# A change to a kernel

A Trainium2 kernel in Tile. Each change is traced through the code before it is run; then its result is given, and at the end why.

## The inputs

From the reference program:

~~~python
D_MODEL = 1024
BATCH = 1
SEQ = 512
DEPTH = 1
GRID_W = 64
CTX_LEN = 256
EPS = 1e-6
MLA_HEADS = 8
MLA_NOPE = 64
MLA_ROPE = 32
MLA_V_HEAD = 64
MLA_Q_LORA = 384
MLA_KV_LORA = 256
MLA_WIDTH = MLA_HEADS * MLA_V_HEAD
MLA_SCALE = (MLA_NOPE + MLA_ROPE) ** -0.5
ROPE_AXIS_DIM = MLA_ROPE // 2
ROPE_THETA = 10000.0
Q_BLOCK = 128
GLA_HEADS = 4
GLA_HEAD_K = 128
GLA_HEAD_V = 128
GLA_KEY = GLA_HEADS * GLA_HEAD_K
GLA_VALUE = GLA_HEADS * GLA_HEAD_V
GLA_QSCALE = GLA_HEAD_K ** -0.5
GATE_RANK = 16
GATE_NORM = 16.0
GLA_CHUNK = 64
D_FF = 2816
CONV_W = 3
IN_SPLITS = (MLA_Q_LORA, MLA_KV_LORA, MLA_ROPE, GLA_KEY, GLA_KEY, GLA_VALUE, GLA_VALUE, 2 * GATE_RANK, 2 * D_MODEL)
IN_COLS = sum(IN_SPLITS)
kernel_name = "hybrid_mla_gla_convglu_dit"
_drawn_inputs = setup_inputs
def setup_inputs(seed: int = 0) -> dict:
    key = jax.random.key(seed)
    ks = jax.random.split(key, 24)
    f32 = jnp.float32
    def normal(k, shape, s=1.0):
        return s * jax.random.normal(k, shape, f32)
    def dense(k, shape, fan_in, gain=1.0):
        return normal(k, shape, gain * fan_in ** -0.5)
    def norm_gain(k, shape):
        return 1.0 + normal(k, shape, 0.05)
    return {
        "x": normal(ks[0], (BATCH, SEQ, D_MODEL)),
        "c": normal(ks[1], (BATCH, D_MODEL)),
        "ctx": normal(ks[2], (BATCH, CTX_LEN, D_MODEL)),
        "c_ctx": normal(ks[3], (D_MODEL,)),
        "w_ada": dense(ks[4], (DEPTH, D_MODEL, 6 * D_MODEL), D_MODEL, 0.5),
        "b_ada": normal(ks[5], (DEPTH, 6 * D_MODEL), 0.01),
        "norm1_g": norm_gain(ks[6], (DEPTH, D_MODEL)),
        "w_in": dense(ks[7], (DEPTH, D_MODEL, IN_COLS), D_MODEL),
        "q_norm_g": norm_gain(ks[8], (DEPTH, MLA_Q_LORA)),
        "w_uq": dense(ks[9], (DEPTH, MLA_Q_LORA, MLA_HEADS * (MLA_NOPE + MLA_ROPE)), MLA_Q_LORA),
        "kv_norm_g": norm_gain(ks[10], (DEPTH, MLA_KV_LORA)),
        "w_ukv": dense(ks[11], (DEPTH, MLA_KV_LORA, MLA_HEADS * (MLA_NOPE + MLA_V_HEAD)), MLA_KV_LORA),
        "gla_w_decay": dense(ks[12], (DEPTH, 2, GATE_RANK, GLA_KEY), GATE_RANK),
        "gla_b_decay": normal(ks[13], (DEPTH, 2, GLA_KEY), 0.1),
        "gla_norm_g": norm_gain(ks[14], (DEPTH, GLA_HEAD_V)),
        "w_br_mla": dense(ks[15], (DEPTH, MLA_WIDTH, D_MODEL), MLA_WIDTH),
        "w_br_gla": dense(ks[16], (DEPTH, GLA_VALUE, D_MODEL), GLA_VALUE),
        "w_out": dense(ks[17], (DEPTH, D_MODEL, D_MODEL), D_MODEL),
        "norm2_g": norm_gain(ks[18], (DEPTH, D_MODEL)),
        "w_up": dense(ks[19], (DEPTH, D_MODEL, 2 * D_FF), D_MODEL),
        "conv_w": dense(ks[20], (DEPTH, CONV_W, CONV_W, D_FF), CONV_W * CONV_W),
        "conv_b": normal(ks[21], (DEPTH, D_FF), 0.01),
        "w_down": dense(ks[22], (DEPTH, D_FF, D_MODEL), D_FF),
        "final_g": norm_gain(ks[23], (D_MODEL,)),
    }
def setup_inputs(seed=0):
    import zlib
    import numpy as np
    out = dict(_drawn_inputs(seed))
    spreads = {}
    factors = {'ctx': 3.775,
     'c_ctx': 3.183,
     'b_ada': 5.415,
     'norm1_g': 4.866,
     'q_norm_g': 8.0,
     'w_uq': 4.111,
     'kv_norm_g': 8.0,
     'gla_w_decay': 3.211,
     'gla_b_decay': 8.0,
     'gla_norm_g': 8.0,
     'norm2_g': 3.533,
     'conv_b': 43.178}
    for name, (base, spread) in spreads.items():
        noise = np.random.default_rng([zlib.crc32(name.encode()), seed]).standard_normal(out[name].shape)
        drawn = base * np.exp(spread * noise) if base else spread * noise
        out[name] = jnp.asarray(drawn.astype(out[name].dtype))
    for name, factor in factors.items():
        out[name] = (out[name] * factor).astype(out[name].dtype)
    return out
~~~

## The kernel

This version passes the check below. Parts that the changes do not touch are left out, as marked.

~~~python
from contextlib import ExitStack
import numpy as np
import concourse.bass as bass
import concourse.tile as tile
from concourse import mybir
from concourse._compat import with_exitstack
F32 = mybir.dt.float32
F32R = mybir.dt.float32r
I32 = mybir.dt.int32
AF = mybir.ActivationFunctionType
ALU = mybir.AluOpType
AX = mybir.AxisListType
T = 512
# ... lines 14 to 16 left out
NH = 8
# ... lines 18 to 23 left out
ATT_SCALE = 96.0 ** -0.5
# ... lines 25 to 36 left out
def _constants():
    k = {}
    i = np.arange(128)
    ident = np.eye(128, dtype=np.float32)
    twice_diag = np.ones((128, 128), np.float32) + ident
    below = ((i[:, None] % 64) < i[None, :64]).astype(np.float32)
    sel = np.zeros((128, 4), np.float32)
    for n in range(4):
        sel[n::32, n] = 1.0
    t = np.arange(T)
    inv = (np.float32(10000.0) ** (-np.arange(0, 16, 2, dtype=np.float32) / np.float32(16))).astype(np.float32)
    ar = (t // 64).astype(np.float32)[:, None] * inv
# ... lines 49 to 58 stand in the diff
NCONST = 128 * 2 + 64 + 4
@with_exitstack
def block_kernel(ctx: ExitStack, tc: tile.TileContext, p, out):
    nc = tc.nc
    pinned, behind = set(), {}
    class Engine:
        def __init__(self, name, eng):
            self.name, self.eng = name, eng
        def __getattr__(self, op):
            fn = getattr(self.eng, op)
            def call(*args, **kw):
                if self.name in behind:
# ... lines 71 to 75 left out
    V, A, G, PE, SY = (Engine("V", nc.vector), Engine("A", nc.scalar), Engine("G", nc.gpsimd),
                       Engine("PE", nc.tensor), Engine("SY", nc.sync))
    cnt = [0]
    def tl(pool, shape, dt, tag, bufs=None):
        cnt[0] += 1
        kw = {} if bufs is None else {"bufs": bufs}
        return pool.tile(shape, dt, name=f"{tag}_{cnt[0]}", tag=tag, **kw)
    cpool = ctx.enter_context(tc.tile_pool(name="cpool", bufs=1))
    small = ctx.enter_context(tc.tile_pool(name="small", bufs=2))
    s4 = ctx.enter_context(tc.tile_pool(name="s4", bufs=30))
# ... lines 86 to 92 left out
    def S4(shape, dt=F32R):
        return tl(s4, shape, dt, "s4")
    def S4f():
        return S4([128, 1024], F32)
    def sm(n, tag, bufs=2):
        return tl(small, [128, n], F32, tag, bufs)
# ... lines 99 to 102 left out
    def f(ap):
        return ap.bitcast(F32)
    def tt(eng, out_, a, b, op):
        return eng.tensor_tensor(out=out_, in0=a, in1=b, op=op)
    def sub(eng, out_, a, b):
        eng.tensor_tensor(out=out_, in0=a, in1=b, op=ALU.subtract)
    def split(hi, lo, src, eng=None):
        A.copy(hi, src)
        sub(eng or G, lo, src, f(hi))
    def mm3(o, sh, sl, mh, ml, first, last):
        PE.matmul(o, lhsT=sh, rhs=mh, start=first, stop=False)
        PE.matmul(o, lhsT=sh, rhs=ml, start=False, stop=False)
        return PE.matmul(o, lhsT=sl, rhs=mh, start=False, stop=last)
# ... lines 116 to 119 left out
    def grp(ap, a):
        return ap.rearrange("p (a b) -> p a b", a=a)
# ... lines 122 to 125 left out
    def rstd(ss, n, inv_n):
        v, r, t = sm(n, f"rv{n}"), sm(n, f"rr{n}"), sm(n, f"rt{n}")
        V.tensor_scalar(out=v, in0=ss, scalar1=inv_n, scalar2=EPS, op0=ALU.mult, op1=ALU.add)
        V.tensor_scalar(out=r.bitcast(I32), in0=v.bitcast(I32), scalar1=-0.5, scalar2=1597463007.0,
                        op0=ALU.mult, op1=ALU.add)
        V.tensor_scalar(out=v, in0=v, scalar1=-0.5, scalar2=None, op0=ALU.mult)
        for _ in range(3):
# ... lines 133 to 140 left out
    def rstd_exp(ss, n, inv_n, v=None):
        r, t = sm(n, f"rr{n}"), sm(n, f"rt{n}")
        if v is None:
            v = sm(n, f"rv{n}")
            V.tensor_scalar(out=v, in0=ss, scalar1=-0.5 * inv_n, scalar2=-0.5 * EPS, op0=ALU.mult, op1=ALU.add)
        A.activation(r, v, AF.Ln, scale=-2.0)
        A.activation(r, r, AF.Exp, scale=-0.5)
# ... lines 148 to 161 left out
    def load_cols(w, c0, n=128, k0=0, k1=KT):
        r = raw_tile()
        load[0] = SY.dma_start(out=k3(r, k1 - k0, n), in_=w[:, k0:k1, c0:c0 + n])
        return r
    def split_w(r, n=1024, eng=None):
        h, l = whl()
        split(h[:, 0:n], l[:, 0:n], r[:, 0:n], eng)
        return h, l
    cst = tl(cpool, [128, NCONST], F32, "cst")
# ... lines 171 to 189 left out
    def mod_part(c0, acc, tile_):
        for k0 in (0, 4):
            r3 = k3(tile_(), 4, 256)
            SY.dma_start(out=r3, in_=w_ada[:, k0:k0 + 4, c0:c0 + 256])
            for k in range(4):
                c_ = csilu[:, k0 + k:k0 + k + 1]
                if k0 + k == 0:
                    V.tensor_scalar(out=acc, in0=r3[:, k, :], scalar1=c_, scalar2=None, op0=ALU.mult)
                else:
                    V.scalar_tensor_tensor(out=acc, in0=r3[:, k, :], scalar=c_, in1=acc, op0=ALU.mult, op1=ALU.add)
        return acc
    def mod_steps(c0, acc, tile_):
        r_ = [k3(tile_(), 4, 256) for _ in range(2)]
        for i in range(2):
            load[0] = SY.dma_start(out=r_[i], in_=w_ada[:, 4 * i:4 * i + 4, c0:c0 + 256])
# ... lines 205 to 225 left out
    def mp_tile():
        return sm(256, "mp", 2)
# ... lines 228 to 235 left out
    def mod_begin(tile_, acc=None):
        begun.append(mod_part(3072 + len(begun) * 256, mp_tile() if acc is None else acc, tile_))
# ... lines 238 to 241 left out
    hTh = [S4([128, 2, 512]) for _ in range(4)]
    hTl = [S4([128, 2, 512]) for _ in range(4)]
# ... lines 244 to 250 left out
    def proj(w, ps, tokens=lat, n=512):
        wh, wl = k3(w[0], 8, 128), k3(w[1], 8, 128)
        for k in range(KT):
            h_, l_ = tokens(k)
            last = mm3(ps[:, 0:n], wh[:, k, :], wl[:, k, :], h_, l_, k == 0, k == 7)
        return last
    LF = S4([128, 1024])
    lfs = LF[:, 0:768]
    wst = S4([128, 1024])
    oT = [None] * 4
    masks = S4f()
    cstat2, filler = masks[:, 0:512], masks[:, 512:1024]
    cstat = [grp(cstat2[:, 256 * i:256 * i + 256], KT) for i in range(2)]
    with tc.tile_pool(name="e1", bufs=1) as e1:
        def EK(n=768, dt=F32):
# ... lines 266 to 272 stand in the diff
        V.memset(cstat2, 0.0)
        V.memset(filler, 1.0)
        G.memset(f(wst), 0.0)
        def load_rows(eng, name, k):
            src = p[name]
            if name == "c_ctx":
                src = src.rearrange("(a b) -> a b", b=128)
            elif name == "gla_b_decay":
                src = src[0].rearrange("x (a b) -> (x a) b", b=128)
            else:
                src = src.rearrange("x (a b) -> (x a) b", b=128)
            r0 = ROW0[name]
            eng.dma_start(out=pk[r0:r0 + k, :] if r0 < NROW1 else pk2[r0 - NROW1:r0 - NROW1 + k, :], in_=src)
        ada, wraw, wj, xs, wq_raw, wkv_raw = {}, {}, {}, {}, [], []
        def load_ada(j):
            ada[j] = S4([128, 8, 128], F32), k3(raw_tile(), 8, 128)
            for i in range(2):
                SY.dma_start(out=ada[j][i], in_=w_ada[:, :, i * 1024 + j * 128:i * 1024 + j * 128 + 128])
        def load_w(j):
            wraw[j] = EK()
            SY.dma_start(out=wraw[j][:, 0:640], in_=w_in[:, j, CQ:CQ + 640])
        def load_x(t):
            xs[t] = S4([128, 1024], F32)
            src = p["x"][0, t * 128:(t + 1) * 128, :] if t < 4 else p["ctx"][0, (t - 4) * 128:(t - 3) * 128, :]
            SY.dma_start(out=xs[t], in_=src)
        def load_wq(k):
            wq_raw.append(EK())
            SY.dma_start(out=wq_raw[k], in_=w_uq[:, k, :])
        def load_wkv(k):
            wkv_raw.append(raw_tile())
            SY.dma_start(out=wkv_raw[k], in_=w_ukv[:, k, :])
        kvw = [[S4([128, 4, 256]) for _ in range(2)] for _ in range(2)]
        wpair = []
        def split_latents(j, parts=(0, 1)):
            r = wraw[j]
            if j % 2 == 0 and 0 in parts:
                wpair[:] = whl()
            wj[j] = [w[:, j % 2 * 384:j % 2 * 384 + 384] for w in wpair]
            both = (([kvw[j // 4][i][:, j % 4, :] for i in range(2)], r[:, 384:640]), (wj[j], r[:, 0:384]))
            for i in parts:
                (h_, l_), w = both[i]
                if len(parts) == 1 and i == 1:
                    V.tensor_copy(h_, w)
                    sub(G, l_, w, f(h_))
                else:
                    split(h_, l_, w)
        wqh, wql = [], []
# ... lines 320 to 331 stand in the diff
                wkv[s] = (S4([128, 1024]), S4([128, 1024])) if s else whl()
            r4 = wkv_raw[k].rearrange("p (h s d) -> p h s d", h=8, s=2)[:, :, s, :]
            hv, lv = [grp(w[:, k * 512:(k + 1) * 512], 8) for w in wkv[s]]
            A.copy(hv, r4)
            sub(G, lv, r4, f(hv))
        def load_misc():
            src = k3(raw_tile(), 8, 128)
            SY.dma_start(out=src[:, :, 0:32], in_=w_in[:, :, CKR:CKR + 32])
            for x in range(2):
                SY.dma_start(out=src[:, :, 64 + 32 * x:80 + 32 * x], in_=w_in[:, :, CLOW + 16 * x:CLOW + 16 * x + 16])
            return src
        def split_misc(src):
            mh, ml_ = S4([128, 8, 128]), S4([128, 8, 128])
            sw_i = src[:, :, 0:32].rearrange("p k (a s d) -> p k a s d", a=2, s=2)
            sw_o = src[:, :, 32:64].rearrange("p k (a s d) -> p k a s d", a=2, s=2)
            lo_o = src[:, :, 64:128].rearrange("p k (x u d) -> p k x u d", x=2, u=2)
# ... lines 348 to 350 left out
            split(mh, ml_, src, V)
            return mh, ml_
        mr = []
        def misc_copy():
            mr.append(S4f())
            for d in range(2):
                A.copy(mr[0][64 * d:64 * d + 32, 0:512], mps[0][64 + 32 * d:96 + 32 * d, :])
        def misc_parts():
            for d in range(2):
                rw = slice(64 * d, 64 * d + 32)
                G.tensor_copy(lfs[rw, 0:512], mr[0][rw, 0:512])
                sub(G, lfs[64 * d + 32:64 * d + 64, 0:512], mr[0][rw, 0:512], f(lfs[rw, 0:512]))
        def decay_weights():
            r, wd2 = S4f(), S4([128, 2, 512])
            for d in range(2):
                SY.dma_start(out=r[64 * d:64 * d + 16, 0:512], in_=p["gla_w_decay"][0, d])
            for d in range(2):
                yield
                rw = slice(64 * d, 64 * d + 16)
                G.tensor_copy(wd2[rw, 0, :], r[rw, 0:512])
                yield
                sub(G, wd2[rw, 1, :], r[rw, 0:512], f(wd2[rw, 0, :]))
                for n in range(3):
                    SY.dma_start(out=f(wst)[64 * d + 16 * n:64 * d + 16 * n + 16, 512 * d:512 * d + 512],
                                 in_=f(wd2)[rw, n % 2, :])
        junk = tl(e1, [128, 1024], mybir.dt.bfloat16, "ph", 2)
        def squared(t0):
            ss = sm(2, "ssx2")
            for t in range(2):
                A.activation(junk, xs[t0 + t], AF.Square, accum_out=ss[:, t:t + 1])
# ... lines 381 to 386 left out
        two, single = [p2(), p2()], [pb() for _ in range(4)]
        accK, accQ, accR, mp = *two, single[0], single[3]
# ... lines 389 to 408 left out
        def columns(j, ctx_, t0, n):
            tps[0] += not ctx_
            tp = (mp if j < 6 else single[2])[:, j % 2 * 256:j % 2 * 256 + 256] if ctx_ else single[1 + tps[0] % 2]
# ... lines 412 to 414 left out
        def modulated(j, ctx_, t0, n, tp):
            ht = EP()
            A.activation(ht[:, 0:128 * n], tp[:, 0:128 * n], AF.Identity, scale=scc[:, j, ctx_:ctx_ + 1],
                         bias=shc[:, j, ctx_:ctx_ + 1])
            h_, l_ = cxt(j) if ctx_ else lat(j, t0 * 128, n * 128)
            V.tensor_copy(h_, ht[:, 0:128 * n])
            sub(V, l_, ht[:, 0:128 * n], f(h_))
        def kv_w(j, k):
            return [kvw[j // 4][i][:, j % 4, k * 128:(k + 1) * 128] for i in range(2)]
        def kv_latents(j, a, b):
            h_, l_ = lat(j, a, b - a)
            for k in range(2):
                mm3(kb_[k][:, a:b], *kv_w(j, k), h_, l_, j == 0 and a == 0, j == 7)
        def q_latents(j, a, b, k0=0, k1=3):
            h_, l_ = lat(j, a, b - a)
            for k in range(k0, k1):
                ws = slice(k * 128, (k + 1) * 128)
                mm3(qb_[k][:, a:b], wj[j][0][:, ws], wj[j][1][:, ws], h_, l_, j == 0 and a == 0, j == 7)
        def fill(ps, n, width=256):
            for _ in range(n):
                mm(ps[:, 0:width], filler[:, 0:128], filler[:, 0:width])
        pinned |= {"PE", "V", "A", "G", "SY"}
        for name, k in ROWS[0:4]:
            load_rows(A, name, k)
        SY.dma_start(out=cst[:, 0:132], in_=p["consts"][:, 0:132])
# ... lines 440 to 449 left out
        ps_ = single[1]
# ... lines 451 to 454 left out
        se, sc_ = sm(16, "se", 1), sm(16, "sc_", 1)
        A.activation(se, cc, AF.Exp, scale=-1.0)
        V.tensor_scalar(out=se, in0=se, scalar1=1.0, scalar2=None, op0=ALU.add)
# ... lines 458 to 461 left out
        G.tensor_copy(cstat[1][:, :, 2:4], cstat[0][:, :, 0:2])
        ss = squared(0)
        PE.transpose(single[2][:, 0:NROW1], pk[0:NROW1, :], ident[0:NROW1, 0:NROW1])
        fill(accK, 1)
        V.tensor_copy(pcol[:, 16:NROW1], single[2][:, 16:NROW1])
# ... lines 467 to 502 left out
        def extra_loads(j):
            if j == 1:
                for name, k in ROWS[4:]:
                    load_rows(G, name, k)
                for (dst, a, b) in ((pw[:, 0, :], 0, 128), (pw[0:70, 1, :], 128, 198)):
                    G.dma_start(out=dst, in_=p["conv_w"][0].rearrange("a b (c d) -> (a b c) d", d=128)[a:b])
                load_ada(4)
                load_w(4)
            elif j == 2:
                load_ada(5)
                load_w(5)
                load_x(4)
                load_x(5)
                SY.dma_start(out=cst[:, 132:NCONST], in_=p["consts"][:, 132:NCONST])
            elif j == 3:
                load_ada(6)
                load_w(6)
                load_ada(7)
                load_w(7)
# ... lines 522 to 530 stand in the diff
                    load_wkv(k)
        def context(a, b):
            tp = [columns(kt, 1, 0, 2) for kt in range(a, b)]
            for kt in range(a, b):
                modulated(kt, 1, 0, 2, tp[kt - a])
        mraw_, ssc = [], sm(2, "ssx2")
        for j in range(1, 8):
            n = j + 1
            if n < 8:
                tp = columns(n, 0, 0, 4)
                rows = modulation(n)
            if j in (5, 6):
# ... lines 543 to 546 left out
            if j == 5:
                ps_ = single[2 - tps[0] % 2]
# ... lines 549 to 564 left out
            if j in (3, 4):
                A.activation(junk, xs[j + 1], AF.Square, accum_out=ssc[:, j - 3:j - 2])
            if j == 3:
                for _ in range(2):
                    cTh.append(S4([128, 4, 256]))
                    cTl.append(S4([128, 4, 256]))
# ... lines 571 to 574 left out
        pinned.discard("SY")
        def spread(ps, r_, n):
            for t in range(n):
                mm(ps[:, t * 128:(t + 1) * 128], r_[:, t:t + 1].broadcast_to([128, 128]), ident)
# ... lines 579 to 584 left out
        kvLh, kvLl, kvC = S4([128, 2, 512]), S4([128, 2, 512]), S4([128, 4, 256])
# ... lines 586 to 593 left out
        def misc(i, k0=0, k1=KT):
            tokens, n = ((lat, 512), (cxt, 256))[i]
            for k in range(k0, k1):
                h_, l_ = tokens(k)
                mm3(mps[i], mwh[:, k, :], mwl[:, k, :], h_, l_, k == 0, k == 7)
        def misc_out(i):
            n = (512, 256)[i]
            for d in range(2):
                src = mps[i][64 + 32 * d:96 + 32 * d, :]
                hi = lfs[64 * d:64 * d + 32, 512 * i:512 * i + n]
                A.copy(hi, src)
                sub(V, lfs[64 * d + 32:64 * d + 64, 512 * i:512 * i + n], src, f(hi))
        VV = [S4([128, 1024]) for _ in range(6)]
        kps, turn = [None], [1]
# ... lines 608 to 630 stand in the diff
            for (a, b, n) in ((0, 512, 0), (512, 768, 1)):
                for k in range(2):
                    ws = slice(k * 512 + pr * 128, k * 512 + (pr + 1) * 128)
                    mh, ml = kvl(k)[n]
                    mm3(kp[:, a:b], wkv[0][0][:, ws], wkv[0][1][:, ws], mh, ml, k == 0, k == 1)
        def key_parts(i):
            kp = kps[0][64 * i:64 * i + 64, 0:768]
            A.copy(kTh[i][0:64, :], kp)
            sub(V, kTl[i][0:64, :], kp, f(kTh[i][0:64, :]))
        def values(t, ps):
            for k in range(2):
                sh, sl = kvl(k, t)
                mm3(ps, sh, sl, *[w[:, k * 512:(k + 1) * 512] for w in wkv[1]], k == 0, k == 1)
        def values_out(t, ps):
            v4 = VV[t].rearrange("p (r b d) -> p r b d", r=4, b=4)
            p4 = ps.rearrange("p (r i d) -> p r i d", r=4, i=2)
            A.copy(v4[:, :, 0::3, :], p4)
            sub(V, v4[:, :, 1:3, :], p4, f(v4[:, :, 0::3, :]))
        q2s, P, open_, exped_ = {}, {h: [] for h in range(NH)}, [], []
        def scores(h, n):
            i, q2 = h % 2, q2s[h]
            cs = slice(n * 128, (n + 1) * 128)
            sp = wide()
            for (a, b) in ((0, 512), (512, 768)):
                mm3(sp[:, a:b], q2[:, 0, cs], q2[:, 1, cs], kTh[i][:, a:b], kTl[i][:, a:b], True, True)
            mx, rs = sm(1, "mx", 4), sm(1, "rs", 4)
# ... lines 657 to 670 stand in the diff
        def heads_out(h, po):
            i, pr = h % 2, h // 2
            if i == 0:
                oT[pr] = S4([128, 2, 512])
            rw, ro = slice(64 * i, 64 * i + 64), slice(64 - 64 * i, 128 - 64 * i)
            hi, lo = oT[pr][rw, 0, :], oT[pr][rw, 1, :]
            A.copy(hi, po[rw, :])
            sub(V, lo, po[rw, :], f(hi))
            tt(V, lo, po[ro, :], f(lo), ALU.add)
        def turned(h, s):
            half, kk = divmod(s, 3)
            tp = single[s % 2]
# ... lines 683 to 686 left out
            ph, pl = tl(e1, [128, 512], F32R, "ph", 2), tl(e1, [128, 512], F32R, "pl", 2)
            A.copy(ph, tp)
            sub(V, pl, tp, f(ph))
# ... lines 690 to 700 left out
        def gla_v_load(i):
            graw.append(S4f())
            SY.dma_start(out=k3(graw[i], 2, 512), in_=w_in[:, 2 * i:2 * i + 2, CGV:CGV + 512])
        def gla_v_split(k):
            if k % 2 == 0:
                whl_[:] = whl()
            wv.append([w[:, k % 2 * 512:k % 2 * 512 + 512] for w in whl_])
            split(*wv[k], graw[k // 2][:, k % 2 * 512:k % 2 * 512 + 512])
        whl_ = []
        def gla_v(t, k0=0, k1=KT):
            if k0 == 0:
                if t % 2 == 0:
                    glav.append(S4([128, 2, 512], F32))
                gps[t] = two[1 - t // 2][:, t % 2 * 512:t % 2 * 512 + 512] if t < 4 else pb()
            for k in range(k0, k1):
                sh, sl = tok(k, t)
                glv[0] = mm3(gps[t], sh, sl, *wv[k], k == 0, k == 7)
            if k1 == KT:
                A.copy(glav[t // 2][:, t % 2, :], gps[t])
        def between(h, s):
            n = ((0, 1, 2, None, 3, None), (None, 0, 1, 2, 3, None))[h % 2][s]
            even = h % 2 == 0
            if h + 2 < NH and even and s == 5:
                key_parts(1)
# ... lines 725 to 741 stand in the diff
            if h == 2:
                next(dw, None)
            if h == 4 and s > 1:
                gla_v_load(s - 2)
            for k in range(KT):
                if (h, s) == gla_steps[k]:
                    gla_v_split(k)
            if (h, s) == (1, 2):
                pinned.add("G")
                misc_parts()
                pinned.discard("G")
            if h == 0 and s < 2:
                values(4 + s, single[3])
                values_out(4 + s, single[3])
            if (h, s) == (6, 5):
                begun.append(mp_tile())
                m0.append(mod_steps(3072, begun[0], raw_tile))
                next(m0[0])
                behind["SY"] = load[0]
            if h == 7:
# ... lines 762 to 768 stand in the diff
        qA, qB, qC = S4([128, 2, 512]), S4([128, 2, 512]), S4([128, 2, 512])
        qch = [qA[:, 0, :], qA[:, 1, :], qC[:, 0, :]]
        qcl = [qB[:, 0, :], qB[:, 1, :], qC[:, 1, :]]
        sums = single[3]
        mps[0], mps[1] = single[2], sums[:, 0:256]
        vk = sm(4, "rv4")
        vq = sm(6, "rv6")
        def q_latent(k):
            g_ = col("q_norm_g", k)
            A.activation(qch[k], qb_[k], AF.Copy, scale=g_)
            V.scalar_tensor_tensor(out=qcl[k], in0=qb_[k], scalar=g_, in1=f(qch[k]), op0=ALU.mult, op1=ALU.subtract)
        def ctx_latents(a, b):
            for j in range(a, b):
                h_, l_ = cxt(j)
                mm3(cb_[0], *kv_w(j, 0), h_, l_, j == 0, False)
                mm3(cb_[1], *kv_w(j, 1), h_, l_, False, j == 7)
        sk, sq = [EK() for _ in range(2)], []
# ... lines 786 to 792 left out
        sq.append(EK())
        A.activation(sq[0][:, 0:512], qb_[0], AF.Square)
        rk = rstd_exp(None, 4, None, vk)
        spread(sums, rk, 4)
        split_wq(1)
        ctx_latents(4, 8)
        for k in (1, 2):
            sq.append(EK())
# ... lines 801 to 804 left out
        A.copy(rb[:, 0:512], sums)
        for k in range(2):
            V.scalar_tensor_tensor(out=kn[k][:, 0:512], in0=kb_[k], scalar=col("kv_norm_g", k), in1=rb[:, 0:512],
                                   op0=ALU.mult, op1=ALU.mult)
            if k == 0:
                sc = EK()
                A.activation(sc[:, 0:512], single[1], AF.Square)
            A.copy(kvLh[:, k, :], kn[k][:, 0:512])
        for k in range(2):
            sub(V, kvLl[:, k, :], kn[k][:, 0:512], f(kvLh[:, k, :]))
        misc(0, 0, 3)
        q_latent(1)
        q_latent(2)
        totals(sums, sq[0:1], 4)
        totals(sums[:, 4:], [sc, sc[:, 256:]], 2)
        misc(0, 3, 8)
        scaled(vq[:, 0:4], sums[:, 0:4], 384)
        scaled(vq[:, 4:6], sums[:, 4:6], 256)
# ... lines 823 to 833 stand in the diff
        for a in (0, 32):
            tt(V, rot2[32 - a:64 - a, 0:512], mps[0][a:a + 32, :], ksin[a:a + 32, :], ALU.mult)
        for k in range(2):
# ... lines 837 to 846 stand in the diff
        kTh, kTl = [EK(768, F32R), EK(768, F32R)], [EK(768, F32R), EK(768, F32R)]
        A.copy(kTh[0][64:128, :], rot[0:64, :])
# ... lines 849 to 863 stand in the diff
        normed(1)
        for w in (kTh, kTl):
            V.tensor_copy(w[1][64:128, :], f(w[0])[64:128, :])
        values_out(1, single[3])
        scores(0, 2)
        normed()
        values_out(2, single[1])
        exped()
        scores(0, 3)
        normed()
        values(3, single[2])
        step = turned(0, 0)
        exped()
        values_out(3, single[2])
        normed()
        pinned.discard("G")
        pend = None
        for h in range(NH):
            po = single[2 + h % 2]
            for s in range(6):
                next_ = turned(h + (s == 5), (s + 1) % 6) if (h, s) != (NH - 1, 5) else None
# ... lines 885 to 891 left out
    def sigmoid(dst, ps):
        A.activation(dst, ps, AF.Exp, scale=-1.0)
        A.activation(dst, dst, AF.Ln, bias=1.0)
        return A.activation(dst, dst, AF.Exp, scale=-1.0)
    yT = [None] * GH
    m1 = [None] * 4
    gt1 = S4([128, 1024], F32)
    G.dma_start(out=gt1, in_=p["b_ada"][0:1, 2048:3072].broadcast_to([128, 1024]))
    gate_ = ctx.enter_context(tc.tile_pool(name="gate", bufs=1))
    gt2 = tl(gate_, [128, 1024], F32, "gt2")
    G.memset(gt2, 0.0)
    SY.dma_start(out=gt2[0:1, :], in_=p["b_ada"][0:1, 5120:6144])
    def gate_part(j, pool):
        acc = gt2[:, j * 256:j * 256 + 256]
        for k0 in (0, 4):
            r3 = k3(tl(pool, [128, 1024], F32, "wa", 2), 4, 256)
            SY.dma_start(out=r3, in_=w_ada[:, k0:k0 + 4, 5120 + j * 256:5376 + j * 256])
            for k in range(4):
                V.scalar_tensor_tensor(out=acc, in0=r3[:, k, :], scalar=csilu[:, k0 + k:k0 + k + 1], in1=acc,
                                       op0=ALU.mult, op1=ALU.add)
    with tc.tile_pool(name="egl", bufs=1) as eg:
        smask = LF[:, 768:1024].bitcast(mybir.dt.bfloat16)
        pinned.add("G")
        G.memset(smask, 1.0)
        G.memset(grp(smask, 4)[:, :, 0:1], 0.0)
        pinned.discard("G")
# ... lines 918 to 923 left out
        def proj_kq(h):
# ... lines 925 to 929 left out
            A.copy(gk, kp[:, 0:768])
            wq = split_w(load_cols(w_in, CGQ + h * 128))
            qp = pb()
            key_end[0] = proj(wq, qp)
            gq = tl(eg, [128, 512], F32, "gq", 1)
            A.activation(gq, qp, AF.Copy, scale=GQ_SCALE)
            return gk, gq
        def decay(h):
# ... lines 938 to 945 left out
            for t1, t2, z in ((T1, T2, z2), (C1, C2, c2)):
                for d in range(2):
                    bd = col("gla_b_decay", 4 * d + h)
                    A.activation(t1[:, d, :], z[d], AF.Abs, bias=bd)
                    V.tensor_scalar(out=t2[:, d, :], in0=z[d], scalar1=bd, scalar2=0.0, op0=ALU.add, op1=ALU.min)
                A.activation(t1, t1, AF.Exp, scale=-1.0)
                A.activation(t1, t1, AF.Ln, bias=1.0)
                sub(V, t2, t2, t1)
# ... lines 954 to 958 left out
            for d, (mi, la, tot) in enumerate(((63, 127, 255), (64, 0, 0))):
                B4 = grp(T1[:, d, :], 4)
                V.tensor_copy(ml[:, 0, 4 * d:4 * d + 4], B4[:, :, mi])
                V.tensor_copy(ml[:, 1, 4 * d:4 * d + 4], B4[:, :, la])
                sub(V, grp(T2[:, d, :], 4), B4, B4[:, :, mi:mi + 1].broadcast_to([128, 4, 128]))
                V.tensor_scalar(out=C2[:, d, :], in0=C1[:, d, :], scalar1=C1[:, d, tot:tot + 1], scalar2=-1.0,
                                op0=ALU.subtract, op1=ALU.mult)
            sub(V, ml[:, 2, :], ml[:, 1, :], ml[:, 0, :])
            A.activation(ml, ml, AF.Exp, scale=1.0 / 16)
            A.activation(T1, T2, AF.Exp, scale=1.0 / 16)
            A.activation(T2, T2, AF.Exp, scale=-1.0 / 16)
            A.activation(C1, C2, AF.Exp, scale=1.0 / 16)
# ... lines 971 to 973 left out
        def apply(kq, dec):
            gk, gq = kq
            T1, T2, C1, C2, ml = dec
            Qp, Qi = S4([128, 2, 512], F32), S4([128, 2, 512], F32)
            tt(G, C1, rep(gk[:, 512:768], 2), C1, ALU.mult)
# ... lines 979 to 985 left out
        def to_tokens(dec, Q):
# ... lines 987 to 992 left out
            V.tensor_copy(C2, grp(tc_, 2))
# ... lines 994 to 996 left out
            A.copy(T1[:, 0, 0:384], tp[:, 0:384])
            A.copy(T1[:, 1, 128:512], tp[:, 640:1024])
            tt(V, g8(Qi), g8(Qp), each(ml[:, 0, :], 128), ALU.mult)
        def states(h, dec):
# ... lines 1001 to 1009 left out
            for d in range(2):
                A.copy(St[:, d, ORDER[d][0], :], up[:, d * 512:d * 512 + 128])
# ... lines 1012 to 1018 left out
        def output(h, dec, Q, St):
            K = dec[1]
            Qp, Qi = Q
            xy = grp(p2(), 4)
            lo_, hi_ = slice(0, 64), slice(64, 128)
            for t in range(4):
                xt = xy[:, t, :]
                c0, c1 = slice(t * 128, t * 128 + 64), slice(t * 128 + 64, t * 128 + 128)
                cs = slice(t * 128, t * 128 + 128)
                mm(grp(xt[hi_, :], 2)[:, :, lo_], K[:, 1, c1], Qp[:, 1, cs])
                mm(xt[lo_, 64:192], K[:, 0, c0], Qp[:, 0, cs])
                mm(xt[hi_, 64:128], K[:, 0, c1], Qp[:, 0, c1])
                mm(xt[lo_, 0:64], K[:, 1, c0], Qp[:, 1, c0])
# ... lines 1032 to 1035 left out
            for hf in range(2):
                rw = slice(64 * hf, 64 * hf + 64)
                V.copy_predicated(grp(Am, 4)[rw, :, rw], below.bitcast(I32).rearrange("p (a b) -> p a b", a=1)[rw]
# ... lines 1039 to 1047 left out
            so = sm(4, "so")
            V.tensor_reduce(out=so, in_=grp(on, 4), op=ALU.add, axis=AX.X)
            ro = rstd_exp(so, 4, 1.0 / 128)
            tt(V, grp(on, 4), grp(op, 4), each(ro, 128), ALU.mult)
# ... lines 1052 to 1060 left out
        def gate_out(h, on, gr):
# ... lines 1062 to 1066 left out
            yT[h] = S4([128, 2, 512])
            split(yT[h][:, 0, :], yT[h][:, 1, :], gr, V)
        def merge_mla(j):
# ... lines 1070 to 1076 left out
            for k in range(4):
                mm3(bm, k3(wbm[0], 4, 128)[:, k, :], k3(wbm[1], 4, 128)[:, k, :], oT[k][:, 0, :], oT[k][:, 1, :], k == 0,
                    k == 3)
            if j % 2 == 0:
                m1[j // 2] = S4([128, 2, 512], F32)
# ... lines 1082 to 1129 left out
    for t in range(4):
        SY.dma_start(out=x2[t], in_=p["x"][0, t * 128:(t + 1) * 128, :])
    mg = [None] * 8
    wo = []
    def load_wo(k, tile_=raw_tile):
        r = tile_()
        load[0] = SY.dma_start(out=r, in_=w_out[:, k, :])
        h_, l_ = S4([128, 1024]), S4([128, 1024])
        split(h_, l_, r, V if k in (5, 7) else G)
        wo.append((h_, l_))
    def up_weights(i):
        return split_w(load_cols(w_up, FF + i * 128)), split_w(load_cols(w_up, i * 128))
    def up_mm(w, ps, a, b):
        for w_, p_ in zip(w, ps):
            wh, wl = k3(w_[0], 8, 128), k3(w_[1], 8, 128)
            for k in range(KT):
                mm3(p_[:, a:b], wh[:, k, :], wl[:, k, :], h2h[k // 2][:, k % 2, a:b], h2l[k // 2][:, k % 2, a:b],
                    k == 0, k == 7)
    with tc.tile_pool(name="emg", bufs=1) as em_:
# ... lines 1149 to 1154 left out
        for j in range(8):
# ... lines 1156 to 1161 left out
            for k in range(4):
                bg_ = mm3(bg, k3(wbg[0], 4, 128)[:, k, :], k3(wbg[1], 4, 128)[:, k, :], yT[k][:, 0, :], yT[k][:, 1, :], k == 0,
# ... lines 1164 to 1168 left out
            mg[j] = S4([128, 2, 512])
# ... lines 1170 to 1180 left out
            if j == 6:
                m_, gh, gl = mp_tile(), *[tl(em_, [128, 1024], F32R, "xn", 3) for _ in range(2)]
                with tc.issue_after(si.ins):
                    A.copy(m_, begun[7])
                    A.copy(gh, gsum)
                sub(V, gl, gsum, f(gh))
# ... lines 1187 to 1199 left out
        h2h = [S4([128, 2, 512]) for _ in range(4)]
        h2l = [S4([128, 2, 512]) for _ in range(4)]
        def w_out_norm(t):
            cs = slice(t * 128, (t + 1) * 128)
            mp = p2()
            for k in range(8):
                for half in range(2):
                    hs = slice(half * 512, (half + 1) * 512)
                    mm3(mp[:, hs], mg[k][:, 0, cs], mg[k][:, 1, cs], wo[k][0][:, hs], wo[k][1][:, hs], k == 0, k == 7)
# ... lines 1209 to 1213 left out
            s2 = sm(1, "s2")
            A.activation(xn, x2[t], AF.Square, accum_out=s2)
# ... lines 1216 to 1245 left out
        w0.append([])
        for c0 in (FF + 256, 256):
            h_, l_ = S4([128, 1024]), S4([128, 1024])
            split(h_, l_, load_cols(w_up, c0))
            w0[2].append((h_, l_))
        z0 = p2()
        ps0.append((z0[:, 0:512], z0[:, 512:1024]))
# ... lines 1253 to 1258 left out
    with tc.tile_pool(name="eff", bufs=1) as ef:
        def up_out(i, ps):
# ... lines 1261 to 1265 left out
            A.activation(ac, gp, AF.Identity, scale=cw(0, 0), bias=col("conv_b", i))
            g3 = gp.rearrange("p (r c) -> p r c", c=64)
            a3 = ac.rearrange("p (r c) -> p r c", c=64)
            for dy in (-1, 0, 1):
                for dx in (-1, 0, 1):
                    if dy == 0 and dx == 0:
                        continue
                    r0, r1 = max(0, -dy), 8 - max(0, dy)
                    c0, c1 = max(0, -dx), 64 - max(0, dx)
                    V.scalar_tensor_tensor(out=a3[:, r0:r1, c0:c1], in0=g3[:, r0 + dy:r1 + dy, c0 + dx:c1 + dx],
                                           scalar=cw(dy, dx), in1=a3[:, r0:r1, c0:c1], op0=ALU.mult, op1=ALU.add)
            gelu.append(A.activation(ac, ac, AF.Gelu))
            if i >= 2 * NP:
                tt(V, ac, vp, ac, ALU.mult)
                hid[i] = S4([128, 2, 512])
                split(hid[i][:, 0, :], hid[i][:, 1, :], ac, V)
            elif i % 2 == 0:
                edge[0] = tl(ef, [128, 1280], F32, "edge", 1)
                z = grp(edge[0], 5)
                tt(V, z[:, 0::4, :], grp(vp, 2), grp(ac, 2), ALU.mult)
                sub(G, z[:, 2, :], z[:, 0, :], z[:, 4, :])
            else:
                z = grp(edge[0], 5)
                second.append(tl(kept, [128, 768], F32, "second", NP))
                q = grp(second[-1], 3)
                tt(V, q[:, 0::2, :], grp(vp, 2), grp(ac, 2), ALU.mult)
                tt(G, z[:, 1, :], z[:, 4, :], q[:, 2, :], ALU.add)
                sub(G, z[:, 3, :], z[:, 1, :], z[:, 0, :])
                sub(G, q[:, 1, :], q[:, 0, :], z[:, 3, :])
                first.append((S4([128, 1024]), S4([128, 1024])))
                split(*first[-1], edge[0][:, 0:1024], V)
        def weight_sums(n):
            r = [tl(ef, [128, 1024], F32, "rawd", 2) for _ in range(2)]
            for i in range(2):
                SY.dma_start(out=r[i], in_=w_down[:, 2 * n + i, :])
            b11, b12, b21, b22 = [z[:, x:x + 512] for z in r for x in (0, 512)]
            sub(V if n else G, b11, b12, b11)
            sub(V if n else G, b12, b22, b12)
            sub(G, b22, b22, b11)
            sub(G, b21, b21, b22)
# ... lines 1306 to 1308 left out
        for i in range(3, NF):
# ... lines 1310 to 1313 left out
            if i == 12:
                gh, gl = split_w(gt2, eng=V)
# ... lines 1316 to 1318 left out
                A.copy(gt2, gp)
            n = (i - 4) // 2
            if 0 <= n < NP:
                with tc.issue_after(load[0].ins):
                    if i % 2 == 0:
                        made = weight_sums(n)
                    else:
                        for k in range(2):
                            SY.dma_start(out=sums_[n][:, k * 1024:k * 1024 + 1024], in_=made[k])
# ... lines 1328 to 1332 left out
        def product(ps, hl, c, w, b, start, stop):
            for t in range(2):
                cs, bs = slice(c + t * 128, c + t * 128 + 128), slice(b, b + 512)
                done[0] = mm3(ps[t], hl[0][:, cs], hl[1][:, cs], w[0][:, bs], w[1][:, bs], start, stop)
# ... lines 1337 to 1341 left out
        def back_hl(n):
            return whl() if n else (S4([128, 1024]), S4([128, 1024]))
        def back_weights(n):
            r = back_raw(n)
            load[0] = SY.dma_start(out=r, in_=w_down[:, 2 * n + 1, :])
            w = back_hl(n)
            split(*w, r, V)
            if n % 2 == 0:
                k = min(2, NP - n)
                r = back_raw(n)
                for i in range(k):
                    SY.dma_start(out=r[:, 512 * i:512 * i + 512], in_=sums_[n + i][:, 1024:1536])
                h_, l_ = back_hl(n)
                split(h_[:, 0:512 * k], l_[:, 0:512 * k], r[:, 0:512 * k], V)
                t4[0] = h_, l_
            h_, l_ = S4([128, 768]), S4([128, 768])
            split(h_, l_, second[n], V)
            return w, t4[0], (h_, l_)
# ... lines 1360 to 1364 left out
        for n in range(NP):
            r = raw_()
            SY.dma_start(out=r[:, 0:512], in_=w_down[:, 2 * n, 0:512])
            SY.dma_start(out=r[:, 512:1024], in_=sums_[n][:, 1536:2048])
            wa = split_w(r, eng=G if n < 2 else V)
            r = raw_()
            SY.dma_start(out=r, in_=sums_[n][:, 0:1024])
            wb = split_w(r, eng=G if n < 2 else V)
# ... lines 1373 to 1377 left out
            if n == 0:
                for k in range(NF - NL, NF):
                    last.append(S4f())
                    load[0] = SY.dma_start(out=last[-1], in_=w_down[:, k, :])
            elif n in (1, 2, 4, 5):
                r = last[len(wl_)]
                with tc.issue_after(done[0].ins):
                    tt(V, r, r, gt2, ALU.mult)
                    wl_.append((S4([128, 1024]), S4([128, 1024])))
                    split(*wl_[-1], r, V)
            if n == NP - 3:
                bw.append(back_weights(0))
        u1, u2, u7, c22 = halves(S4f()), halves(S4f()), halves(S4f()), halves(S4f())
        for t in range(2):
            A.copy(u1[t], p1[t])
# ... lines 1393 to 1409 left out
        x2 = [S4f() for _ in range(4)]
        for n in range(NP):
            if n:
                bw.append(back_weights(n))
            if n == NP - 4:
                with tc.issue_after(load[0].ins):
                    for t in (2, 3, 0, 1):
                        SY.dma_start(out=x2[t], in_=x2_[t])
                    SY.dma_start(out=fg, in_=p["final_g"].rearrange("(a b) -> a b", a=1).broadcast_to([128, 1024]))
# ... lines 1419 to 1423 left out
        def gated(t, half, src, plus):
            hs = slice(512 * half, 512 * half + 512)
            if src is not None:
                tt(V, plus, src, plus, ALU.add)
# ... lines 1428 to 1438 left out
        for t in range(4):
            acc.append(halves(p2()) if t < 2 else [pb(), pb()])
        def down(k, t, half, w, a=0, n=512):
            cs, hs = slice(t * 128, (t + 1) * 128), slice(half * 512 + a, half * 512 + a + n)
            mm3(acc[t][half][:, a:a + n], hid[k][:, 0, cs], hid[k][:, 1, cs], w[0][:, hs], w[1][:, hs], k == NF - NL,
# ... lines 1444 to 1446 left out
        for t in range(4):
# ... lines 1448 to 1450 left out
            ss = sm(len(parts), f"ssf{len(parts)}")
# ... lines 1452 to 1455 left out
            for i, (a, b) in enumerate(parts):
# ... lines 1457 to 1466 left out
                else:
                    cs = slice(t * 128, (t + 1) * 128)
                    rest = pb()[:, 0:256]
                    for n in range(NL):
                        hd, w = hid[NF - NL + n], wl_[n]
                        mm3(rest, hd[:, 0, cs], hd[:, 1, cs], w[0][:, a:b], w[1][:, a:b], n == 0, n == NL - 1)
# ... lines 1473 to 1517 left out
~~~

## The check

Each version is built for the chip and then run in the instruction-level simulator with its race detector on. The run must end, and the outputs must be finite and agree with the reference within bounds. A version can fail by a data race, a semaphore race, a deadlock, NaN or inf, wrong values, a read of memory that it has not written, or a refusal by the build. The simulator fills memory that was never written with NaN and refuses most reads of bytes that still belong to an earlier tile. Tile gives a tile its slot at its first write; tiles of one tag take their slots in the order in which the code first writes them, while other ready work may be reordered; a deadlock over slots is found when the kernel is built.

## Change 1, to the kernel above

~~~diff
--- before.py
+++ after.py
@@ -49,10 +49,7 @@
     ac = (t % 64).astype(np.float32)[:, None] * inv
     cos = np.concatenate([np.cos(ar), np.cos(ar), np.cos(ac), np.cos(ac)], 1).astype(np.float32)
     sin = np.concatenate([-np.sin(ar), np.sin(ar), -np.sin(ac), np.sin(ac)], 1).astype(np.float32)
-    qt = np.zeros((128, T), np.float32)
-    qt[0:64] = ATT_SCALE
-    qt[64:96] = cos.T * np.float32(ATT_SCALE)
-    qt[96:128] = -sin.T * np.float32(ATT_SCALE)
+    qt = np.concatenate([np.tile(cos.T, (4, 1)), np.tile(-sin.T, (4, 1))], 1).astype(np.float32)
     kt = np.concatenate([cos.T, cos.T, -sin.T, sin.T], 0).astype(np.float32)
     return np.ascontiguousarray(
         np.concatenate([ident, sel, twice_diag, below, qt, kt], 1).astype(np.float32))
@@ -266,7 +263,7 @@
             return tl(e1, [128, n], dt, "kT", 4)
         def EP():
             return tl(e1, [128, 768], F32, "P", 4)
-        qtab = tl(e1, [128, 512], F32, "qtab")
+        qtab = tl(e1, [128, 1024], F32, "qtab")
         X0 = tl(e1, [128, 512], F32, "X", 1)
         pk, pk2, pw = X0[:, 0:128], X0[:, 128:256], grp(X0[:, 256:512], 2)
         kcos, ksin = tl(e1, [128, 512], F32, "pl", 2), tl(e1, [128, 512], F32, "pl", 2)
@@ -320,12 +317,12 @@
         def split_wq(k):
             r3 = grp(wq_raw[k], 8)
             h_, l_ = whl()
-            h3, l3 = grp(h_, 8), grp(l_, 8)
-            for (a, b, c) in ((0, 96, 0), (96, 128, 64)):
-                A.copy(h3[:, :, a:b], r3[:, :, c:c + b - a])
-                sub(V, l3[:, :, a:b], r3[:, :, c:c + b - a], f(h3[:, :, a:b]))
-            wqh.append(h3)
-            wql.append(l3)
+            for (c0, a, b) in ((0, 0, 64), (512, 64, 96)):
+                h3, l3 = [grp(w[:, c0:c0 + 8 * (b - a)], 8) for w in (h_, l_)]
+                A.copy(h3, r3[:, :, a:b])
+                sub(V, l3, r3[:, :, a:b], f(h3))
+            wqh.append(h_)
+            wql.append(l_)
         wkv = {}
         def split_wkv(s, k):
             if k == 0:
@@ -522,9 +519,9 @@
             elif j == 4:
                 for k in range(2):
                     load_wq(k)
-                SY.dma_start(out=qtab, in_=p["consts"][:, NCONST:NCONST + 512])
-                SY.dma_start(out=kcos[0:64, :], in_=p["consts"][0:64, NCONST + 512:NCONST + 1024])
-                SY.dma_start(out=ksin[0:64, :], in_=p["consts"][64:128, NCONST + 512:NCONST + 1024])
+                SY.dma_start(out=qtab, in_=p["consts"][:, NCONST:NCONST + 1024])
+                SY.dma_start(out=kcos[0:64, :], in_=p["consts"][0:64, NCONST + 1024:NCONST + 1536])
+                SY.dma_start(out=ksin[0:64, :], in_=p["consts"][64:128, NCONST + 1024:NCONST + 1536])
                 mraw_.append(load_misc())
                 load_wq(2)
                 for k in range(2):
@@ -608,23 +605,28 @@
         def wide():
             turn[0] += 1
             return two[turn[0] % 2]
-        def q_mm(h, qp):
+        def q_mm(c0, qp):
             for k in range(3):
-                mm3(qp, wqh[k][:, h, :], wql[k][:, h, :], qch[k], qcl[k], k == 0, k == 2)
-        def q_table(qp):
-            X = tl(e1, [128, 512], F32, "X", 1)
-            tt(V, X, qp, qtab, ALU.mult)
-            return X
-        def q_parts(h, X):
-            q2 = S4([128, 2, 512])
-            A.copy(q2[:, 0, :], X)
-            sub(G if h else V, q2[:, 1, :], X, f(q2[:, 0, :]))
-            q2s[h] = q2
-        def q_out(h, qp):
-            q_parts(h, q_table(qp))
-        def prep_q(h, qp):
-            q_mm(h, qp)
-            q_out(h, qp)
+                mm3(qp, wqh[k][:, c0:c0 + 128], wql[k][:, c0:c0 + 128], qch[k], qcl[k], k == 0, k == 2)
+        rope = []
+        def q_rope(qp):
+            rope[:] = [tl(e1, [128, 2, 512], F32R, "rope", 2) for _ in range(2)]
+            for i in range(2):
+                tt(V, f(rope[i][:, 1, :]), qp, qtab[:, 512 * i:512 * i + 512], ALU.mult)
+            for r in rope:
+                A.copy(r[:, 0, :], f(r[:, 1, :]))
+        def q_rope_low(eng):
+            for r in rope:
+                sub(eng, r[:, 1, :], f(r[:, 1, :]), f(r[:, 0, :]))
+        def q_rows(h):
+            q2s[h] = S4([128, 2, 512])
+            r0 = h % 4 * 32
+            for i in range(2):
+                SY.dma_start(out=f(q2s[h])[64 + 32 * i:96 + 32 * i, :, :], in_=f(rope[i])[r0:r0 + 32, :, :])
+        def q_parts(h, qp):
+            src, q2 = qp[h % 2 * 64:h % 2 * 64 + 64, :], q2s[h]
+            A.copy(q2[0:64, 0, :], src)
+            sub(V, q2[0:64, 1, :], src, f(q2[0:64, 0, :]))
         def keys(pr):
             kp = wide()
             kps[0] = kp
@@ -657,14 +659,15 @@
             V.tensor_reduce(out=mx, in_=sp[:, 0:768], op=ALU.max, axis=AX.X, negate=True)
             pt = EP() if n < 2 else raw_tile()[:, 0:768]
             P[h].append(pt)
-            open_.append((pt, rs, sp, mx))
+            open_.append((pt, rs, sp, mx, n))
         def exped():
-            for pt, rs, sp, mx in open_:
-                A.activation(pt, sp[:, 0:768], AF.Exp, bias=mx, accum_out=rs)
+            for pt, rs, sp, mx, n in open_:
+                A.activation(mx, mx, AF.Copy, scale=rqs[:, n:n + 1])
+                A.activation(pt, sp[:, 0:768], AF.Exp, bias=mx, scale=rqs[:, n:n + 1], accum_out=rs)
             exped_.extend(open_)
             open_.clear()
         def normed(n=4):
-            for pt, rs, sp, mx in exped_[:n]:
+            for pt, rs, *_ in exped_[:n]:
                 V.reciprocal(rs, rs)
                 G.tensor_scalar(out=pt, in0=pt, scalar1=rs, scalar2=1.0, op0=ALU.mult, op1=ALU.mult)
             del exped_[:n]
@@ -725,17 +728,22 @@
             exped()
             if h + 1 < NH and n is not None:
                 scores(h + 1, n)
-            if h + 2 < NH and even and s == 5:
-                prep_q(h + 2, single[3])
-            if h + 2 < NH and not even and s == 1:
-                q_parts(h + 2, X_[0])
+            if h + 2 < NH and even and s == 4:
+                q_mm(64 * h + 128, single[3])
+                for x in (h + 2, h + 3):
+                    q_parts(x, single[3])
             if h > 0 and s == (2, 0)[h % 2]:
                 heads_out(*pend)
-            if h + 2 < NH and not even and s == 0:
+            if (h, s) == (1, 0):
                 qp = wide()[:, 0:512]
-                q_mm(h + 2, qp)
-                X_[0] = q_table(qp)
+                q_mm(640, qp)
+                q_rope(qp)
             normed()
+            if (h, s) == (1, 1):
+                q_rope_low(G)
+            if h + 2 < NH and even and s == 3:
+                for x in (h + 2, h + 3):
+                    q_rows(x)
             if h + 2 < NH and (h % 2, s) == (0, 3):
                 keys(h // 2 + 1)
                 key_parts(0)
@@ -762,7 +770,7 @@
                 gla_v(*gla_fill[s])
                 for _ in range(2 if s else 0):
                     next(m0[0], None)
-        dw, X_ = decay_weights(), [None]
+        dw = decay_weights()
         gla_steps = [(4, 5), (5, 0), (5, 5), (6, 0), (6, 3), (6, 4), (6, 5), (7, 0)]
         gla_fill = [(0, 0, 2), (0, 2, 4), (0, 4, 6), (0, 6, 8), (1, 0, 4), (1, 4, 8)]
         cb_ = [single[1][:, 0:256], single[1][:, 256:512]]
@@ -823,11 +831,13 @@
         rq = rstd_exp(None, 6, None, vq)
         split_wq(2)
         spread(sums, rq[:, 4:6], 2)
-        spread(single[0], rq[:, 0:4], 4)
+        rqs = sm(4, "rqs", 1)
+        V.tensor_scalar(out=rqs, in0=rq[:, 0:4], scalar1=ATT_SCALE, scalar2=None, op0=ALU.mult)
         A.copy(rb[:, 0:256], sums[:, 0:256])
         for s_ in (0, 1):
             for k in range(2):
                 split_wkv(s_, k)
+        q_mm(512, two[1][:, 512:1024])
         q_mm(0, two[1][:, 0:512])
         rot, rot2, kc = EP(), EP(), kn[0]
         tt(V, rot[0:64, 0:512], mps[0][0:64, :], kcos[0:64, :], ALU.mult)
@@ -837,10 +847,13 @@
             V.scalar_tensor_tensor(out=kc[:, 256 * k:256 * k + 256], in0=cb_[k], scalar=col("kv_norm_g", k),
                                    in1=rb[:, 0:256], op0=ALU.mult, op1=ALU.mult)
         A.copy(kvC[:, 0:2, :], kc[:, 0:512].rearrange("p (k n) -> p k n", k=2))
-        tt(V, qtab, qtab, single[0], ALU.mult)
+        q_rope(two[1][:, 512:1024])
         sub(V, kvC[:, 2:4, :], kc[:, 0:512].rearrange("p (k n) -> p k n", k=2), f(kvC[:, 0:2, :]))
         misc(1)
-        q_out(0, two[1][:, 0:512])
+        q_rope_low(V)
+        for x in (0, 1):
+            q_rows(x)
+        q_parts(0, two[1][:, 0:512])
         tt(V, rot[0:64, 0:512], rot[0:64, 0:512], rot2[0:64, 0:512], ALU.add)
         keys(0)
         A.copy(rot[0:64, 512:768], mps[1][0:64, :])
@@ -849,15 +862,13 @@
         sub(V, kTl[0][64:128, :], rot[0:64, :], f(kTh[0][64:128, :]))
         values(0, single[0])
         key_parts(0)
-        q_mm(1, single[1])
         misc_out(1)
         key_parts(1)
         values_out(0, single[0])
         misc_copy()
-        X1 = q_table(single[1])
+        q_parts(1, two[1][:, 0:512])
+        values(1, single[3])
         scores(0, 0)
-        q_parts(1, X1)
-        values(1, single[3])
         scores(0, 1)
         values(2, single[1])
         exped()
~~~

### Trace

1. The diff, hunk by hunk.
- `_constants`: `qt` goes from [128,512] to [128,1024] and loses `ATT_SCALE`; `kt` moves 512 columns right.
- `qtab` becomes 1024 columns wide (+2048 B a partition).
- `split_wq`: columns 0:512 hold the nope weights, 512:768 the rope weights.
- `extra_loads`: three DMA column ranges.
- `q_mm` takes a column; `q_rope`, `q_rope_low` and `q_rows` are new, and `q_parts` is rewritten; tag `rope` is 2 x [128,2,512]; q2 tiles are S4.
- `exped`/`normed`: five-tuples, with `rqs` scaling the exponent.
- `between`: Q work moves to s 3 and 4 of even heads, and to (1,0) and (1,1).
- Prologue: `rqs` in tag `rqs`; `single[0]` no longer takes the spread; `q_mm(512)` uses `two[1][:, 512:1024]`; `values(1, single[3])` moves up.

2. Constants. 128+4+128+64 = 324 = NCONST. `cos.T` is [32,512], tiled four times to [128,512]; with the sine half it is [128,1024]. `kt` keeps [128,512]. The loads read NCONST to NCONST+1024, then to NCONST+1536, which is the end of the array. Closed, with the DRAM declaration taken to follow the array (not printed).

3. Weights. `grp(wq_raw[k], 8)` is 8 x 96. Nope goes to 8*64 = 512 columns at 0, rope to 8*32 = 256 at 512. Every `q_mm` column range lies in 0:768: 0, 128, 256 and 384 are head pairs, 512 and 640 are heads 0-3 and 4-7. Columns 768:1024 are never written and never read.

4. Is the math the same? Formerly rows 64:96 were rope times cos and 96:128 rope times -sin. `q_rows` copies `rope[0]` rows to 64:96 and `rope[1]` rows to 96:128, with `r0 = h % 4 * 32`: head 0 gives 0, head 3 gives 96, head 7 gives 96 of the second pair. `q_parts` takes PSUM rows 0:64 or 64:128 by parity, matching column 64*h. At (0,4) `64 * h + 128` is 128 for heads 2,3; at (4,4) it is 384 for heads 6,7. The dropped factor is per token and positive: `scale=rqs[:, n:n + 1]` multiplies scores whose partitions are the tokens of tile n, and `mx`, the negated maximum, is multiplied by the same value before serving as bias. Softmax is the old one.

5. Operand legality. `q_rope` on V has one PSUM input and one SBUF input. `q_rope_low(G)` touches only SBUF. `q_parts` on V reads PSUM at 64 and SBUF at 0, as `key_parts` does; only one input is in SBUF, so the different-quadrant hazard needing two SBUF inputs does not arise. The DMA is SBUF to SBUF, F32 to F32, partitions in dim 0 on both sides. The in-place `sub` reads and writes identical addresses; the Trainium skill gives two-input elementwise ops no 2-port mode, so no half-split overlap appears. AF.Copy with a pointer scale already stands in `q_latent`.

6. Are hi and lo complete before `q_rows` reads? V writes f(r[:,1,:]), A copies it to r[:,0,:], and the subtraction rewrites r[:,1,:]. In the prologue `q_rope_low(V)` precedes `q_rows(0)`; in the loop (1,1) precedes (2,3). Tile adds the waits between these conflicting accesses. `scores(2, 0)` at (1,1) follows (0,3) and (0,4), so all 128 rows of q2s[2] are written. Closed.

7. The `rope` ring. The first pair is read for heads 0-3, the last at (0,3). The second pair is first written at (1,0), later in code, and waits for those DMAs. No earlier reader lies behind it.

8. PSUM. `two[1]` is written by `q_mm(512)` and `q_mm(0)` in separate banks. `keys(0)` takes turn 2, `two[0]`; `scores(0, 0)` takes turn 3, `two[1]`, after `q_parts(1, ...)` in code. `single[3]` holds `mps[1]` until `misc_out(1)` and the rot copy, all before `values(1, single[3])`. In the loop, head 1's `po` in `single[3]` is read by `heads_out` at (2,2), `q_mm` writes at (2,4), and head 3 takes it at (3,0). Removing `wide()` at (3,0) and (5,0) shifts parity; each `sp` is exponentiated at the next `between`, and `key_parts(1)` at s 5 reads `kps` before the following wide buffer is written. Closed.

9. Do earlier q2 tiles deadlock the 30 S4 slots? At (0,3): hT 8, LF and wst 2, cT 4, kvL/kvC 3, VV 6, qA-qC 3, mr 1 = 27; q2[1], [2], [3] make 30. If `masks` still lives, q2[3] waits for `scores(1, 3)` at (0,4), whose PE work needs no new q2. mr also frees in `misc_parts`.

10. At (2,3): 26 without mr, plus oT[0], q2[3], r and wd2 = 30; q2[4] and q2[5] make 32. Is there a cycle? q2[3] frees after `scores(3, 3)` at (2,4), which precedes the `q_parts(4)` copies. r frees after the G subtraction of the fifth `next(dw)` at (2,4); G is not pinned then, and its inputs r and wd2 already have slots. wd2's DMAs are on SY, also unpinned, so they can pass the waiting `q_rows`. No freeing instruction needs q2[4] or q2[5].

11. At (4,3): 26 + oT 2 + q2[5] + graw[0] = 30, and q2[6], q2[7], graw[1] follow. `keys(3)` in the same step frees kvLh, kvLl and kvC, and needs none of the three. graw[2] and graw[3] follow q2[5] and qA-qC, which free at (4,4). Closed.

12. Space: +2048 + 8192 = 10240 B in e1, plus `rqs`. Printed e1 tags now sum to kT 12288, P 12288, qtab 4096, X 2048, pl 4096, ph 4096, rope 8192 = 47104 B. Pools for `whl` and `raw_tile` are left out. The final phase carries the same common pools plus second 9*3072 = 27648 (NP = 9, from NF = 22 and four `wl_`), gt2 4096, rawd 8192, edge 5120 and at least 2048 for `ac`: 47104 or more. That phase already fits, so the printed e1 tags stay no higher than an accepted level. Tags in left-out lines remain a residual risk.

13. Tuple users: `open_` is appended with five fields, `exped` unpacks five, `normed` uses `*_`. `X_` disappears with both of its printed uses. `rqs` is bound before the first `exped()`.

14. Weighing. No printed line gives a fault. The riskiest new access is the `q_rows` DMA taking S4 slots at (2,3) with 32 tiles wanted; it is closed by `scores(h + 1, n)` standing ahead of `q_parts` and by the independent `next(dw, None)`. Space is the remaining doubt. The forecast is a pass.

Verdict before the run: it passes the check (chance of passing: 79 in 100).

### Result

The version passed the check.

## Why change 1 passed

A near version deadlocked:

~~~text
DeadlockException: Deadlock detected!
Tile s4_135_755 (needed by I-1168, InstTensorCopy from kernel.py::70) is waiting for a slot of tag 's4' of pool 's4' (bufs=30); all of that tag's slots are held by s4_100_505, s4_11_83, s4_128_748, s4_129_749, s4_12_84, s4_130_750, s4_131_751, s4_132_752, s4_133_753, s4_134_754, s4_137_757, s4_138_758, s4_139_759, s4_13_85, s4_14_86, s4_15_87, s4_164_940, s4_165_941, s4_168_972, s4_169_973, s4_16_88, s4_171_1008, s4_176_1049, s4_17_89, s4_18_90, s4_19_91, s4_20_92, s4_97_502, s4_98_503, s4_99_504.
If the tiles on a line above must be live at the same time, raise bufs= for their tag or give some of them another tag.
[cut]
~~~

From that version to this one:

~~~diff
--- before.py
+++ after.py
@@ -611,5 +611,5 @@
         rope = []
         def q_rope(qp):
-            rope[:] = [S4([128, 2, 512]) for _ in range(2)]
+            rope[:] = [tl(e1, [128, 2, 512], F32R, "rope", 2) for _ in range(2)]
             for i in range(2):
                 tt(V, f(rope[i][:, 1, :]), qp, qtab[:, 512 * i:512 * i + 512], ALU.mult)
~~~

`q_rope` gives its two tiles their own tag, "rope", in pool `e1`. The S4 point that decides is (0,0), where `values_out(4 + s, single[3])` first writes VV[4]; VV[5] follows at (0,1), after `values(5)` has read wkv[1] for the last time.

Counting by name there: hTh and hTl 8, LF and wst 2, cTh and cTl 4, kvLh, kvLl and kvC 3, VV[0] to VV[4] 5, qA to qC 3, wkv[1] 2, q2s[1] 1, mr 1. That is 29 of the 30 slots of `s4`; two rope tiles beside them would make 31.

The near version took the rope pair from S4. Following the creation order, its holders likely read: s4_164 and s4_165 wkv[1], s4_168 and s4_169 the rope pair, s4_171 q2s[1], s4_176 mr. The waiter s4_135 is then VV[4], whose first write is `A.copy(v4[:, :, 0::3, :], p4)`. The message names all 30 holders.

Each candidate release lies later: the rope pair is last read by `q_rows` at (0,3), mr by `misc_parts()` at (1,2), q2s[1] by `scores(1, 3)` at (0,4), and wkv[1] by `values(5)`, which needs `single[3]` emptied by the waiting copy and its subtraction.

With the pair outside S4, two slots remain for VV[4] and VV[5]. After `values(5)` the two wkv[1] slots serve q2s[2] and q2s[3]. The deciding rule, a slot taken at the first write in code order, stands under The check; that a slot is held until the last access fits the message's list of holders.

On a chip. No chip run of this version is shown, and a pass in the simulator leaves that open.

The trace in hindsight. The forecast was right. Steps 9 to 11 asked the right question, slots of S4, but began at (0,3) and so missed an earlier tight point: VV[4] beside the two wkv[1] tiles, 29 here and 31 with the rope pair in S4, likely the place where the near version stopped.

Step 14 calls the `q_rows` DMA at (2,3) the riskiest new access, a judgement about this version that the pass does not refute; the near version, with the rope pair in S4, failed earlier, at a tile copy, likely `values_out(4, ...)`, which the trace did not weigh. The counts 27, 30 and 32 at (0,3) and (2,3) hold.

The open doubt about `masks` is likely settled: following the creation order its tile is s4_21, which is not among the holders. Step 12 rested on left-out tags and sizes; the pass settles that the space suffices.

To carry over. When a change adds tiles that live across several loop steps, count the slots of their tag from the first step on, including operands still held by pending reads such as wkv[1] and not only at the steps that the change edits.
